# A change to a kernel

A Trainium2 kernel in raw Bass for eight cores. Each change is traced through the code before it is run; then its result is given, and at the end why.

## The inputs

From the reference program:

~~~python
D_MODEL = 1024
BATCH = 4
SEQ = 8192
DEPTH = 2
DEC_BATCH = 8
DEC_SEQ = 32
PAST_LEN = 1024
CHUNK = 64
EPS = 1e-6
N_HEADS = 16
N_KV_HEADS = 2
GROUP = N_HEADS // N_KV_HEADS
HEAD_DIM = 64
WINDOW = 128
WINDOW_CHUNKS = WINDOW // CHUNK
ATTN_WIDTH = N_HEADS * HEAD_DIM
KV_WIDTH = N_KV_HEADS * HEAD_DIM
POOL_WINDOWS = (2, 4, 8, 16)
POOL_GROUPS = 4
POOL_GROUP_WIDTH = D_MODEL // 8
POOL_WIDTH = POOL_GROUPS * POOL_GROUP_WIDTH
POOL_STATE = 16 - 1
SGU_LEN = 128
SGU_GROUPS = 4
SGU_GROUP_WIDTH = D_MODEL // 8
SGU_WIDTH = SGU_GROUPS * SGU_GROUP_WIDTH
N_BRANCH = 3
Q_END = ATTN_WIDTH
K_END = Q_END + KV_WIDTH
V_END = K_END + KV_WIDTH
POOL_END = V_END + POOL_WIDTH
SU_END = POOL_END + SGU_WIDTH
SV_END = SU_END + SGU_WIDTH
N_IN = SV_END + N_BRANCH * D_MODEL
IN_SPLITS = (Q_END, K_END, V_END, POOL_END, SU_END, SV_END)
D_FF = 2816
CONV_W = 3
kernel_name = "chunk_causal_hybrid_gated_encoder_step"
def setup_inputs(seed: int = 0) -> dict:
    key = jax.random.key(seed)
    ks = jax.random.split(key, 28)
    def nrm(k, shape, scale):
        return jax.random.normal(k, shape, jnp.float32) * scale
    win_cache = min(WINDOW, PAST_LEN)
    return {
        "x_prompt": nrm(ks[0], (BATCH, SEQ, D_MODEL), 1.0),
        "x_sample": nrm(ks[1], (DEC_BATCH, DEC_SEQ, D_MODEL), 1.0),
        "c_prompt": nrm(ks[2], (BATCH, D_MODEL), 1.0),
        "c_sample": nrm(ks[3], (DEC_BATCH, D_MODEL), 1.0),
        "cache_k_win": nrm(ks[4], (DEPTH, DEC_BATCH, win_cache, N_KV_HEADS, HEAD_DIM), 1.0),
        "cache_v_win": nrm(ks[5], (DEPTH, DEC_BATCH, win_cache, N_KV_HEADS, HEAD_DIM), 1.0),
        "state_pool": nrm(ks[6], (DEPTH, DEC_BATCH, POOL_STATE, POOL_WIDTH), 1.0),
        "state_ffn_conv": nrm(ks[7], (DEPTH, DEC_BATCH, CONV_W - 1, D_FF), 1.0),
        "norm1_g": 1.0 + nrm(ks[8], (DEPTH, D_MODEL), 0.05),
        "norm2_g": 1.0 + nrm(ks[9], (DEPTH, D_MODEL), 0.05),
        "w_ada": nrm(ks[10], (DEPTH, D_MODEL, 6 * D_MODEL), 0.5 * D_MODEL ** -0.5),
        "b_ada": nrm(ks[11], (DEPTH, 6 * D_MODEL), 0.02),
        "w_in": nrm(ks[12], (DEPTH, D_MODEL, N_IN), D_MODEL ** -0.5),
        "attn_sink": nrm(ks[13], (DEPTH, N_HEADS), 0.5),
        "w_o_attn": nrm(ks[14], (DEPTH, ATTN_WIDTH, D_MODEL), ATTN_WIDTH ** -0.5),
        "pool_w": nrm(ks[15], (DEPTH, POOL_GROUPS, POOL_GROUP_WIDTH, POOL_GROUP_WIDTH), POOL_GROUP_WIDTH ** -0.5),
        "pool_scale": 1.0 + nrm(ks[16], (DEPTH, POOL_WIDTH), 0.1),
        "w_o_pool": nrm(ks[17], (DEPTH, POOL_WIDTH, D_MODEL), POOL_WIDTH ** -0.5),
        "sgu_norm_g": 1.0 + nrm(ks[18], (DEPTH, SGU_WIDTH), 0.05),
        "sgu_w": nrm(ks[19], (DEPTH, SGU_GROUPS, SGU_LEN, SGU_LEN), SGU_LEN ** -0.5),
        "sgu_b": 1.0 + nrm(ks[20], (DEPTH, SGU_GROUPS, SGU_LEN), 0.1),
        "w_o_sgu": nrm(ks[21], (DEPTH, SGU_WIDTH, D_MODEL), SGU_WIDTH ** -0.5),
        "w_out": nrm(ks[22], (DEPTH, D_MODEL, D_MODEL), D_MODEL ** -0.5),
        "ffn_w_up": nrm(ks[23], (DEPTH, D_MODEL, 2 * D_FF), D_MODEL ** -0.5),
        "ffn_conv_w": nrm(ks[24], (DEPTH, CONV_W, D_FF), CONV_W ** -0.5),
        "ffn_conv_b": nrm(ks[25], (DEPTH, D_FF), 0.02),
        "ffn_w_down": nrm(ks[26], (DEPTH, D_FF, D_MODEL), D_FF ** -0.5),
        "final_norm_g": 1.0 + nrm(ks[27], (D_MODEL,), 0.05),
    }
~~~

## The kernel

This version passes the check below. Parts that the changes do not touch are left out, as marked.

~~~python
import numpy as np
from contextlib import ExitStack
import concourse.bass as bass
import concourse.mybir as mybir
from concourse.bass_utils import run_bass_kernel_spmd
F32 = mybir.dt.float32
BF16 = mybir.dt.bfloat16
AF = mybir.ActivationFunctionType
ALU = mybir.AluOpType
D = 1024
KT = 8
DFF = 2816
FT = 22
EPS = 1e-6
HALO = 384
HALF = 4096
NTOK = HALO + HALF
NTILES = 9
NBUF = 4
S_N1G, S_N2G, S_PSC, S_CW, S_CB, S_BADA, S_SINK, S_SNG, S_SGB = 0, 8, 16, 20, 86, 108, 156, 172, 176
NS = 688
KINDS = ([("sv", 0, 4096), ("q", 0, 4096), ("q", 1, 4096), ("kv", 0, 2048), ("pu", 0, 4096), ("su", 0, 4096)]
         + [("gate", i, 3072) for i in range(8)] + [("wo", i, 4096) for i in range(4)] + [("wout", i, 4096) for i in range(2)]
         + [("up", i, 4096) for i in range(11)] + [("down", i, 2816) for i in range(8)])
ROW = {k[:2]: n for n, k in enumerate(KINDS)}
WIDTH = {k[:2]: k[2] for k in KINDS}
ITEMS = [(0, 0)]
# ... lines 28 to 30 left out
NI = len(ITEMS)
IDX = {it: i for i, it in enumerate(ITEMS)}
class Sig:
    def __init__(self, name):
        self.name, self.h, self.n, self.at = name, None, 0, {}
    def up(self, key, by):
        self.n += by
        self.at[key] = self.n
        return by
class Banks:
    def __init__(self):
        self.full = [Sig("full%d" % b) for b in range(8)]
        self.free = [Sig("free%d" % b) for b in range(8)]
        self.again()
    def again(self):
        self.turn, self.bank, self.before, self.tenants, self.now = 0, {}, {}, [[] for _ in range(8)], [None] * 8
    def take(self, key, b=None, wide=1):
        if b is None:
            b = self.turn % 8
            self.turn += 1
        self.bank[key] = b
        self.before[key] = [k for k in self.now[b:b + wide] if k is not None]
        self.now[b:b + wide] = [key] * wide
        self.tenants[b].append(key)
        return b
    def count(self, lets):
        for b in range(8):
            n = 0
            for key in self.tenants[b]:
                n += lets[key]
                self.free[b].at[key] = n
class Ins:
    def __init__(self, raw, lets):
        self.raw, self.lets = raw, lets
    def then_inc(self, sig, key, by=1):
        if sig.name[:4] == "free":
            self.lets[key] = self.lets.get(key, 0) + 1
        else:
            sig.up(key, by)
        if self.raw is not None:
            self.raw.then_inc(sig.h, by)
class Eng:
    def __init__(self, raw, lets):
        self.raw, self.lets, self.met = raw, lets, {}
    def wait_ge(self, sig, key):
        if self.raw is None:
            return
        v = sig.at[key]
        if self.met.get(sig.name, 0) < v:
            self.met[sig.name] = v
            self.raw.wait_ge(sig.h, v)
    def matmul(self, out, l, r, start, stop):
        return Ins(self.raw and self.raw.matmul(out, lhsT=l, rhs=r, start=start, stop=stop), self.lets)
    def activation(self, **kw):
        return Ins(self.raw and self.raw.activation(**kw), self.lets)
    def tensor_tensor(self, **kw):
        return Ins(self.raw and self.raw.tensor_tensor(**kw), self.lets)
    def scalar_tensor_tensor(self, **kw):
        return Ins(self.raw and self.raw.scalar_tensor_tensor(**kw), self.lets)
    def tensor_scalar(self, **kw):
        return Ins(self.raw and self.raw.tensor_scalar(**kw), self.lets)
    def tensor_copy(self, **kw):
        return Ins(self.raw and self.raw.tensor_copy(**kw), self.lets)
    def reciprocal(self, out, in_):
        return Ins(self.raw and self.raw.reciprocal(out, in_), self.lets)
    def memset(self, ap, v):
        return Ins(self.raw and self.raw.memset(ap, v), self.lets)
    def dma_start(self, **kw):
        return Ins(self.raw and self.raw.dma_start(**kw), self.lets)
class Seg:
    def __init__(self, kind, c0, n, r):
        self.kind, self.c0, self.n, self.r = kind, c0, n, r
        self.cs = slice(c0, c0 + n)
def prompt_cols(t):
    return HALO if t == 0 else 512
def cols(t):
    return HALO + 32 if t == 0 else 512
def first(i, what):
    t, l = ITEMS[i]
    if t:
        return 0
    return {"in": (0, 128), "mix": (128, 256), "ff": (128, HALO - 32), "y": (HALO, HALO)}[what][l]
def segs(i, what):
    t, c0 = ITEMS[i][0], first(i, what)
    out = [Seg("P", c0, prompt_cols(t) - c0, 0)]
    return out + ([Seg("S", HALO, 32, 1)] if t == 0 else [])
def span(i, what):
    return slice(first(i, what), cols(ITEMS[i][0]))
def blocks(i):
    t = ITEMS[i][0]
    out = [(c // 128, c, 128) for c in range(first(i, "mix"), prompt_cols(t), 128)]
    return out + ([(HALO // 128, HALO, 32)] if t == 0 else [])
def key_blocks(i):
    t = ITEMS[i][0]
    return range(first(i, "in") // 128, prompt_cols(t) // 128)
def steps(i):
    return [(c0, n, hh) for _, c0, n in blocks(i) for hh in range(2)]
def early(j, m):
    if j == NI - 1:
        return range(8) if m == 2 else range(0)
    return (range(0, 3), range(3, 6), range(6, 8), range(0))[m]
def ada_after(i, kind, g):
    if i == 0 and kind == "gate":
        return 0, 4 + g
    if i == 0 and kind == "up":
        return 1, g
    if i == 1 and (kind, g) == ("gate", 0):
        return 1, 11
    return None
def build_program():
    nc = bass.Bass("TRN2", target_bir_lowering=False)
    st = ExitStack()
    def din(name, shape):
        return nc.dram_tensor(name, list(shape), F32, kind="ExternalInput").ap()
    def dout(name, shape):
        return nc.dram_tensor(name, list(shape), F32, kind="ExternalOutput").ap()
# ... lines 147 to 178 left out
    def sb(name, shape, dt):
        return st.enter_context(nc.sbuf_tensor("sb_" + name, list(shape), dt))
    XT = [sb("xT%d" % i, [128, KT, 512], F32) for i in range(3)]
    HT = [sb("hT%d" % i, [128, KT, 512], BF16) for i in range(2)]
    qT = sb("qT", [128, KT, 512], BF16)
    yaT = sb("yaT", [128, KT, 512], BF16)
    Gf = sb("G", [128, 24 * 256], F32)
    G = Gf[:].bitcast(BF16).rearrange("p (f c) -> p f c", c=512)
    puTb = Gf[:, 2048:2048 + 4 * 528].rearrange("p (g c) -> p g c", c=528)
    wtmp = [Gf[:, 4160 + 528 * i:4160 + 528 * (i + 1)] for i in range(2)]
    KK = [sb("KK%d" % l, [128, 128 + 512], BF16) for l in range(2)]
    VV = [sb("VV%d" % l, [128, 5, 2, 66], BF16) for l in range(2)]
# ... lines 191 to 198 left out
    vn = sb("vn", [128, 4, 512], BF16)
# ... lines 200 to 214 left out
    ones_bf = sb("ones_bf", [128, 128], BF16)
# ... lines 216 to 227 left out
    P = [Pf[g][:].bitcast(BF16) for g in range(2)]
    yn = [sb("yn%d" % i, [128, 512], BF16) for i in range(2)]
    den = [sb("den%d" % i, [128, 8], F32) for i in range(2)]
    psum = st.enter_context(nc.psum_tensor("ps", [128, 8, 512], F32))
    sguw_f = acc[0][:, :].rearrange("p (g i) -> p g i", g=4)
    sgumask = acc[1][:, 0:128]
    ps = Banks()
    lets = {}
    W = [Sig("w%d" % i) for i in range(NBUF)]
    XIN = [Sig("x_in%d" % i) for i in range(3)]
    OUT = [Sig("out%d" % i) for i in range(2)]
    LD, LDS, LDG, LDC, SGW, SNGR, YOUT = [Sig(n) for n in (
        "loads", "state_loads", "cast_loads", "cache_rows", "sguw_in", "sngr_in", "y_out")]
    SC, SQ, RSTD, H, RS, SSQ, LN, AB, ACC0, GELU, PUIN, ES = [Sig(n) for n in (
        "silu_c", "squares", "rstd", "h", "rs4", "ss4", "act_step", "ab", "acc0", "gelu_a", "pool_state_in", "exp_sink")]
    INIT, MOD, NT, FIN, SQF, DT, VN, SS0, PU, SGU, PM, M, APV, ACC, ROWS, STEP = [Sig(n) for n in (
        "constants", "mod", "norm_tmp", "y_rows", "squares_f", "d", "vn", "ss4_zero", "pool_kept", "sgu", "p_masked",
        "merged", "a_kept", "acc", "rows", "dve_step")]
    signals = (W + XIN + OUT + ps.full + ps.free + [LD, LDS, LDG, LDC, SGW, SNGR, YOUT, SC, SQ, RSTD, H, RS, SSQ, LN, AB, ACC0, GELU, PUIN,
               ES, INIT, MOD, NT, FIN, SQF, DT, VN, SS0, PU, SGU, PM, M, APV, ACC, ROWS, STEP])
    for s in signals:
        s.h = st.enter_context(nc.semaphore("s_" + s.name))
    def evicted(key):
        return ps.free[ps.bank[key]], key
    groups = [("ada", 0, g) for g in range(4)]
    def queue(i, kind, n):
        for g in range(n):
            groups.append((i, kind, g))
            if ada_after(i, kind, g):
                groups.append(("ada",) + ada_after(i, kind, g))
    def queue_in(i):
        for kind, n in (("q", 2), ("kv", 1), ("pu", 1), ("su", 1)):
            queue(i, kind, n)
    queue(0, "sv", 1)
    queue_in(0)
# ... lines 263 to 278 left out
    def pe_program(e):
        def bank(key, b=None, wide=1):
            b = ps.take(key, b, wide)
            for k in ps.before[key]:
                e.wait_ge(*evicted(k))
            return psum[:, b, :], ps.full[b]
        def group(key, k):
            n = place[key]
            e.wait_ge(W[n % NBUF], n)
            return wbuf[n % NBUF][:, 0:WIDTH[key[1:]]].rearrange("p (k c) -> p k c", k=k)
        def done(gkey, said):
            used[place[gkey]] = said
            after = ada_after(*gkey)
            if after:
                mod_group(*after)
        def mod_group(l, g):
            key = ("ada", l, g)
            n = place[key]
            e.wait_ge(W[n % NBUF], n)
            wv = wbuf[n % NBUF][:].rearrange("p (k c) -> p k c", k=8)
            pb, full = bank(key)
            e.wait_ge(SC, 0)
            for f4 in range(4):
                for k in range(KT):
                    ins = e.matmul(pb[:, 2 * f4:2 * f4 + 2], wv[:, k, f4 * 128:(f4 + 1) * 128], scT[:, k, :], k == 0, k == KT - 1)
            ins.then_inc(full, key)
            used[place[key]] = (full, key)
        def norm(i, w, b=None):
            what = {1: "in", 2: "ff", "f": "y"}[w]
            key, cs = (i, "n", w), span(i, what)
            pb, full = bank(key, b)
            e.wait_ge(INIT, "ones")
            for k in range(KT):
                if w == "f":
                    e.wait_ge(SQF, (i, k))
                    src = G if i < NI - 1 else HT[0]
                else:
                    e.wait_ge(SQ, (i, w, k))
                    src = HT[i % 2]
                ins = e.matmul(pb[:, cs], ones_bf[:], src[:, k, cs], k == 0, k == KT - 1)
            ins.then_inc(full, key)
        def proj(i, key, wv, col0, what, w):
            pb, full = bank(key)
            cs = span(i, what)
            for k in range(KT):
                e.wait_ge(H, (i, w, k))
                ins = e.matmul(pb[:, cs], wv[:, k, col0:col0 + 128], HT[i % 2][:, k, cs], k == 0, k == KT - 1)
            ins.then_inc(full, key)
            return full, key
        def rows(i, key, c0, n, wv, cs):
            pb, full = bank(key)
            for k in range(KT):
                ins = e.matmul(pb[0:n, 0:cs.stop - cs.start], HT[i % 2][:, k, c0:c0 + n], wv[:, k, cs], k == 0, k == KT - 1)
            ins.then_inc(full, key)
            return full, key
        def gate_rows(j):
            wv = group((j, "sv", 0), 8)
            for k in range(KT):
                e.wait_ge(H, (j, 1, k))
            for b, c0, n in blocks(j):
                said = rows(j, (j, "sv", b), c0, n, wv, slice(0, 512))
            done((j, "sv", 0), said)
        def project(j):
            if j < NI:
                t, l = ITEMS[j]
                sample, last = t == 0, t == NTILES - 1
                nP = prompt_cols(t)
                for gq in range(2):
                    wv = group((j, "q", gq), 8)
                    for f4 in range(4):
                        said = proj(j, (j, "q", gq * 4 + f4), wv, f4 * 128, "mix", 1)
                    done((j, "q", gq), said)
            if j >= 1:
                norm(j - 1, 2)
            if j >= 2 and ITEMS[j - 2][1] == 1:
                norm(j - 2, "f")
            if j < NI:
                wv = group((j, "kv", 0), 8)
                said = proj(j, (j, "k"), wv, 0, "in", 1)
                pb, full = bank((j, "v"))
                for b in key_blocks(j):
                    for k in range(KT):
                        ins = e.matmul(pb[:, b * 128:(b + 1) * 128], HT[j % 2][:, k, b * 128:(b + 1) * 128], wv[:, k, 128:256],
                                       k == 0, k == KT - 1)
                ins.then_inc(full, (j, "v"))
                said = full, (j, "v")
                if sample or last:
                    said = rows(j, (j, "kvrows"), HALO if sample else nP - 128, 32 if sample else 128, wv, slice(0, 256))
                done((j, "kv", 0), said)
                wv = group((j, "pu", 0), 8)
                for g4 in range(4):
                    said = proj(j, (j, "pu", g4), wv, g4 * 128, "in", 1)
                if sample or last:
                    said = rows(j, (j, "purows"), HALO if sample else nP - 32, 32, wv, slice(0, 512))
                done((j, "pu", 0), said)
                wv = group((j, "su", 0), 8)
                for g4 in range(4):
                    said = proj(j, (j, "su", g4), wv, g4 * 128, "mix", 1)
                done((j, "su", 0), said)
        def pool_map(j, gi, b=None):
            t, l = ITEMS[j]
            cs = span(j, "mix")
            e.wait_ge(LDG, "all")
            pb, full = bank((j, "pool", gi), b)
            e.wait_ge(DT, (j, gi))
            if t == 0:
                e.wait_ge(DT, (j, "s", gi))
            e.matmul(pb[:, cs], poolw[l][:, gi, :], dT[:, gi, cs], True, True).then_inc(full, (j, "pool", gi))
        def gate_sum(j, g4, b=None):
            l = ITEMS[j][1]
            e.wait_ge(INIT, ("sguw", 1))
            e.wait_ge(VN, (j, blocks(j)[-1][0]))
            pb, full = bank((j, "sgu", g4), b)
            for b, c0, n in blocks(j):
                ins = e.matmul(pb[:, c0:c0 + n], vn[0:n, b, g4 * 128:(g4 + 1) * 128], sguw[l][0:n, g4, 0:n], True, True)
            ins.then_inc(full, (j, "sgu", g4))
        def merge(i):
            l = ITEMS[i][1]
            cs = span(i, "mix")
            ps.turn = 1
            for m in range(4):
# ... lines 400 to 404 left out
                if m == 0:
                    e.wait_ge(*evicted((i, "pool", 3)))
                    e.wait_ge(SGU, (i, 3))
                    e.wait_ge(*evicted((i, "t", len(steps(i)) - 1)))
                wb = group((i, "wo", m), 1)[:, 0, :]
# ... lines 410 to 434 left out
        def up(i):
            t, l = ITEMS[i]
            ps.turn = 8 - (55 if t in (0, NTILES - 1) else 44) % 8
            for j in range(11):
                wv = group((i, "up", j), 8)
                for fi in range(2):
                    proj(i, (i, "a", 2 * j + fi), wv, fi * 128, "ff", 2)
                    said = proj(i, (i, "b", 2 * j + fi), wv, 256 + fi * 128, "ff", 2)
                if t in (0, NTILES - 1):
                    said = rows(i, (i, "arows", j), HALO if t == 0 else 480, 32, wv, slice(0, 256))
                done((i, "up", j), said)
# ... lines 446 to 474 left out
        def values(j, r):
# ... lines 476 to 478 left out
            for g in range(2):
                e.wait_ge(PM, (j, r, g))
                for x in range(4):
                    for kb in range(2):
# ... lines 483 to 491 left out
        def turn(j, r):
            c0, nq, hh = steps(j)[r]
            pb, full = bank((j, "t", r), 6)
            e.wait_ge(*evicted((j, "o", r)))
            for x in range(4):
                ins = e.matmul(pb[:, x * nq:(x + 1) * nq], yn[r % 2][0:nq, 128 * x:128 * x + 128], ident[0:nq, 0:nq], True, True)
            ins.then_inc(full, (j, "t", r))
        def both(i):
            j = i + 1
            n = len(steps(j)) if j < NI else 0
            if n:
# ... lines 503 to 507 left out
                e.wait_ge(LDG, "all")
                e.wait_ge(INIT, "rest")
            for r in range(max(n, 8 if i >= 0 else 0)):
                if r < n:
# ... lines 512 to 543 left out
    ROWSLOT = {key: n % 2 for n, key in enumerate(outs)}
    def act_program(e):
        def psum_of(key):
            b = ps.bank[key]
            e.wait_ge(ps.full[b], key)
            return psum[:, b, :], ps.free[b]
        def x_ready(i, w, k):
            t, l = ITEMS[i]
            if w == 2:
                e.wait_ge(*evicted((i, "out", k)))
            elif l == 0:
                e.wait_ge(XIN[t % 3], t)
            else:
                e.wait_ge(*evicted((IDX[t, 0], "down", k)))
        def square(i, w, k):
            cs = span(i, "in" if w == 1 else "ff")
            x_ready(i, w, k)
            e.activation(out=HT[i % 2][:, k, cs], in_=XT[ITEMS[i][0] % 3][:, k, cs], func=AF.Square).then_inc(SQ, (i, w, k))
        def root(i, w):
            cs = span(i, {1: "in", 2: "ff", "f": "y"}[w])
            r, key = rstd[w == 2], (i, "n", w)
            pb, free = psum_of(key)
            done = [f for f in range(i - 2 if w == 1 else i) if ITEMS[f][1] == 1]
            if w != 2 and done:
                e.wait_ge(FIN, (done[-1], 7))
            e.activation(out=r[:, cs], in_=pb[:, cs], func=AF.Ln, bias=epsb[:, 0:1], scale=1.0 / D).then_inc(free, key)
            e.wait_ge(free, key)
            e.activation(out=r[:, cs], in_=r[:, cs], func=AF.Exp, scale=-0.5).then_inc(RSTD, (i, w))
        def shift(i, w, k):
            l = ITEMS[i][1]
            e.wait_ge(MOD, (l, "A" if w == 1 else "B"))
            e.wait_ge(NT, (i, w, k))
            for sg in segs(i, "in" if w == 1 else "ff"):
                ins = e.activation(out=HT[i % 2][:, k, sg.cs], in_=acc[k % 4][:, sg.cs], func=AF.Identity,
                                   bias=modT[l][:, (0 if w == 1 else 24) + k, sg.r:sg.r + 1])
            ins.then_inc(H, (i, w, k))
        def project(j):
            if j < NI:
                t, l = ITEMS[j]
                nP, sample = prompt_cols(t), t == 0
                e.wait_ge(SS0, j)
            places = blocks(j) if j < NI else []
            for b, c0, n in places:
                pb, free = psum_of((j, "sv", b))
                e.activation(out=acc[b][0:n, :], in_=pb[0:n, :], func=AF.Gelu_apprx_tanh).then_inc(free, (j, "sv", b))
                e.wait_ge(free, (j, "sv", b))
                e.activation(out=vn[0:n, b, :], in_=acc[b][0:n, :], func=AF.Square, accum_out=ss4[0:n, b:b + 1]).then_inc(SSQ, (j, b))
            if j >= 1:
                for k in range(KT):
                    square(j - 1, 2, k)
            if j < NI:
                cs = span(j, "mix")
                for f in range(KT):
                    pb, free = psum_of((j, "q", f))
                    e.activation(out=qT[:, f, cs], in_=pb[:, cs], func=AF.Copy, scale=0.125).then_inc(free, (j, "q", f))
                e.wait_ge(SSQ, (j, places[-1][0]))
                e.activation(out=rs4[:, 0:4], in_=ss4[:, 0:4], func=AF.Ln, bias=epsb[:, 0:1], scale=1.0 / 512).then_inc(LN, (j, "rs"))
                e.wait_ge(LN, (j, "rs"))
                e.activation(out=rs4[:, 0:4], in_=rs4[:, 0:4], func=AF.Exp, scale=-0.5).then_inc(RS, j)
            if j >= 1:
                root(j - 1, 2)
            if j >= 2 and ITEMS[j - 2][1] == 1:
                root(j - 2, "f")
            if j < NI:
                if t:
                    e.wait_ge(PU, IDX[t - 1, l])
                else:
                    e.wait_ge(INIT, "rest")
                    e.wait_ge(LDS, "all")
                if j >= 1:
                    e.wait_ge(M, (j - 1, 7))
                e.activation(out=puTb[:, :, 0:16], in_=pust[l][:], func=AF.Copy).then_inc(PUIN, j)
            for s in range(4):
                if j >= 1:
                    shift(j - 1, 2, 2 * s)
                    shift(j - 1, 2, 2 * s + 1)
                if j < NI:
                    pb, free = psum_of((j, "pu", s))
                    ki = first(j, "in")
                    ins = e.activation(out=puTb[:, s, 16 + ki:16 + nP], in_=pb[:, ki:nP], func=AF.Copy)
                    if sample:
                        ins = e.activation(out=puTs[l][:, s, 16:48], in_=pb[:, HALO:HALO + 32], func=AF.Copy)
                    ins.then_inc(free, (j, "pu", s))
            if j < NI:
                for g4 in range(4):
                    pb, free = psum_of((j, "su", g4))
                    e.activation(out=uuT[:, g4, cs], in_=pb[:, cs], func=AF.Gelu_apprx_tanh).then_inc(free, (j, "su", g4))
        def pooled(j, gi):
            l = ITEMS[j][1]
            cs = span(j, "mix")
            pb, free = psum_of((j, "pool", gi))
            e.activation(out=dT[:, gi, cs], in_=pb[:, cs], func=AF.Copy, scale=sm[l][:, S_PSC + gi:S_PSC + gi + 1]).then_inc(
                free, (j, "pool", gi))
# ... lines 637 to 651 left out
        def up(i):
# ... lines 653 to 657 left out
            def gelu(f):
                for sg in parts:
                    e.wait_ge(ACC, (i, f, sg.kind))
                    ins = e.activation(out=acc[f % 4][:, sg.cs], in_=acc[f % 4][:, sg.cs], func=AF.Gelu_apprx_tanh, bias=cb[:, f:f + 1])
                ins.then_inc(GELU, (i, f))
            e.wait_ge(M, (i, 7))
            if i + 1 < NI:
                e.wait_ge(VN, (i + 1, blocks(i + 1)[-1][0]))
            for f in range(FT):
                if f >= 2:
                    e.wait_ge(ACC, (i, f - 2, parts[-1].kind))
                if f >= 4:
                    e.wait_ge(*evicted((i, "b", f - 4)))
                pa, free = psum_of((i, "a", f))
                if f == 0 and t:
                    e.wait_ge(APV, (IDX[t - 1, l], FT - 1))
                for sg in parts:
                    a0 = 0 if sg.kind == "P" else 388
# ... lines 676 to 708 left out
        def turned(j, r):
            c0, nq, hh = steps(j)[r]
            pb, free = psum_of((j, "t", r))
            e.activation(out=yaT[:, 4 * hh:4 * hh + 4, c0:c0 + nq], in_=pb[:, 0:4 * nq].rearrange("p (x q) -> p x q", x=4),
                         func=AF.Copy).then_inc(free, (j, "t", r))
        def both(i):
            j = i + 1
            n = len(steps(j)) if j < NI else 0
            left = list(range(KT)) if i + 2 < NI - 1 else []
            for r in range(max(n, 8 if i >= 0 else 0)):
                if r < n:
                    exps(j, r)
                if n and i >= 0 and r < 4:
                    pooled(j, r)
                if 1 <= r <= n:
                    turned(j, r - 1)
                while left and left[0] < (r if i == 0 else 2 * r):
                    square(i + 2, 1, left.pop(0))
            for k in left:
                square(i + 2, 1, k)
            if n and n == max(n, 8 if i >= 0 else 0):
                turned(j, n - 1)
            if i + 2 < NI - 1:
                root(i + 2, 1)
        e.wait_ge(LD, "all")
        e.activation(out=scT[:], in_=cT[:], func=AF.Silu).then_inc(SC, 0)
        for l in range(2):
            e.activation(out=es[l][:], in_=sm[l][:, S_SINK:S_SINK + 16], func=AF.Exp).then_inc(ES, l)
        e.wait_ge(INIT, "ones")
        for k in range(KT):
            square(0, 1, k)
        root(0, 1)
        for k in range(KT):
            shift(0, 1, k)
        project(0)
# ... lines 744 to 752 left out
    def dve_program(e):
        step = [0]
        def settle(ins):
            ins.then_inc(STEP, step[0])
            e.wait_ge(STEP, step[0])
            step[0] += 1
        def psum_of(key):
            b = ps.bank[key]
            e.wait_ge(ps.full[b], key)
            return psum[:, b, :], ps.free[b]
        def scaled(i, w, k):
            t, l = ITEMS[i]
            e.wait_ge(RSTD, (i, w))
            if k >= 4:
                e.wait_ge(H, (i, w, k - 4))
            for sg in segs(i, "in" if w == 1 else "ff"):
                ins = e.scalar_tensor_tensor(out=acc[k % 4][:, sg.cs], in0=XT[t % 3][:, k, sg.cs], scalar=(s1 if w == 1 else s2)[l][:, k, sg.r:sg.r + 1],
                                             in1=rstd[w == 2][:, sg.cs], op0=ALU.mult, op1=ALU.mult)
            ins.then_inc(NT, (i, w, k))
        def squares_f(i):
            t, cs = ITEMS[i][0], span(i, "y")
            out = G if i < NI - 1 else HT[0]
            if i + 1 < NI:
                e.wait_ge(M, (i + 1, 7))
            for k in range(KT):
                e.wait_ge(*evicted((i, "down", k)))
                e.tensor_tensor(out=out[:, k, cs], in0=XT[t % 3][:, k, cs], in1=XT[t % 3][:, k, cs], op=ALU.mult).then_inc(SQF, (i, k))
        def final(i):
            t, cs = ITEMS[i][0], span(i, "y")
            e.wait_ge(RSTD, (i, "f"))
            for k in range(KT):
                e.scalar_tensor_tensor(out=XT[t % 3][:, k, cs], in0=XT[t % 3][:, k, cs], scalar=fng[:, k:k + 1], in1=rstd[0][:, cs],
                                       op0=ALU.mult, op1=ALU.mult).then_inc(FIN, (i, k))
        def row_slot(key):
            n = outs.index(key)
            if n >= 2:
                e.wait_ge(OUT[n % 2], outs[n - 2])
            return rowb[n % 2]
        def leave(key, n, width):
            pb, free = psum_of(key)
            slot = row_slot(key)
            e.tensor_copy(out=slot[0:n, 0:width], in_=pb[0:n, 0:width]).then_inc(free, key)
        def mod(l, g):
            pb, free = psum_of(("ada", l, g))
            bada = sm[l][:, S_BADA + 4 * g:S_BADA + 4 * g + 4]
            ins = e.tensor_tensor(out=modT[l][:, 4 * g:4 * g + 4, :], in0=pb[:, 0:8].rearrange("p (f r) -> p f r", r=2),
                                  in1=bada.unsqueeze(2).to_broadcast([128, 4, 2]), op=ALU.add)
            ins.then_inc(free, ("ada", l, g))
            if g == 3:
                e.wait_ge(free, ("ada", l, g))
                n1g = sm[l][:, S_N1G:S_N1G + 8].unsqueeze(2).to_broadcast([128, 8, 2])
                e.scalar_tensor_tensor(out=s1[l][:], in0=modT[l][:, 8:16, :], scalar=1.0, in1=n1g, op0=ALU.add,
                                       op1=ALU.mult).then_inc(MOD, (l, "A"))
                e.wait_ge(MOD, (l, "A"))
            if g == 11:
                e.wait_ge(free, ("ada", l, g))
                n2g = sm[l][:, S_N2G:S_N2G + 8].unsqueeze(2).to_broadcast([128, 8, 2])
                e.scalar_tensor_tensor(out=s2[l][:], in0=modT[l][:, 32:40, :], scalar=1.0, in1=n2g, op0=ALU.add, op1=ALU.mult)
                e.tensor_scalar(out=g1h[l][:], in0=modT[l][:, 16:24, :], scalar1=0.5, scalar2=None, op0=ALU.mult).then_inc(MOD, (l, "B"))
                e.wait_ge(MOD, (l, "B"))
        def after(i, kind, g):
            m = ada_after(i, kind, g)
            if m:
                mod(*m)
        def windows(key, buf, n, c0, lo, head):
            for gi, w in enumerate((2, 4, 8, 16)):
                u = cur = buf[:, gi, :]
                at, width, turn = lo, 1, 0
                while width < w:
                    nb = wtmp[turn]
                    turn ^= 1
                    at += width
                    settle(e.tensor_tensor(out=nb[:, at:16 + n], in0=cur[:, at:16 + n], in1=cur[:, at - width:16 + n - width], op=ALU.add))
                    cur = nb
                    width *= 2
                ins = e.scalar_tensor_tensor(out=dT[:, gi, c0 + lo:c0 + n], in0=cur[:, 16 + lo:16 + n], scalar=1.0 / w, in1=u[:, 16 + lo:16 + n],
                                             op0=ALU.mult, op1=ALU.subtract)
                if head:
                    tb = wtmp[turn]
                    settle(ins)
                    settle(e.tensor_tensor(out=tb[:, 0:16], in0=cur[:, 16:32], in1=poolinv[:, gi, :], op=ALU.mult))
                    ins = e.tensor_tensor(out=dT[:, gi, c0:c0 + 16], in0=tb[:, 0:16], in1=u[:, 16:32], op=ALU.subtract)
                ins.then_inc(DT, key + (gi,))
                e.wait_ge(DT, key + (gi,))
        def zero_sums(j):
            if j:
                e.wait_ge(RS, j - 1)
            e.memset(ss4[:], 0.0).then_inc(SS0, j)
        def project(j):
            if j >= 2 and ITEMS[j - 2][1] == 1:
                squares_f(j - 2)
            if j < NI:
                t, l = ITEMS[j]
                nP, sample, last = prompt_cols(t), t == 0, t == NTILES - 1
                if t:
                    jp = IDX[t - 1, l]
                    n0 = prompt_cols(t - 1)
                    e.wait_ge(*evicted((jp, "k")))
                    e.wait_ge(*evicted((jp, "v")))
                    e.tensor_copy(out=KK[l][:, 0:128], in_=KK[l][:, n0:n0 + 128])
                    if t == 1:
                        settle(e.tensor_scalar(out=VV[l][:, 0, :, :], in0=VV[l][:, n0 // 128, :, :], scalar1=coremask[:, 0:1], scalar2=None,
                                               op0=ALU.mult))
                    else:
                        settle(e.tensor_copy(out=VV[l][:, 0, :, :], in_=VV[l][:, n0 // 128, :, :]))
                e.wait_ge(RS, j)
                for b, c0, n in blocks(j):
                    e.tensor_scalar(out=vn[0:n, b, :], in0=acc[b][0:n, :], scalar1=rs4[0:n, b:b + 1], scalar2=None,
                                    op0=ALU.mult).then_inc(VN, (j, b))
                if sample:
                    slot = row_slot((j, "osgu"))
                    b = blocks(j)[-1][0]
                    e.wait_ge(SNGR, l)
                    e.scalar_tensor_tensor(out=slot[0:32, :], in0=acc[b][0:32, :], scalar=rs4[0:32, b:b + 1], in1=sngr[:, :], op0=ALU.mult,
                                           op1=ALU.mult).then_inc(ROWS, (j, "osgu"))
                    e.wait_ge(ROWS, (j, "osgu"))
                e.wait_ge(VN, (j, blocks(j)[-1][0]))
            if j >= 1:
                for k in range(KT):
                    scaled(j - 1, 2, k)
            if j < NI:
# ... lines 874 to 894 left out
                else:
                    ins = e.tensor_copy(out=pust[l][:], in_=puTb[:, :, nP:nP + 16])
                ins.then_inc(PU, j)
                windows((j,), puTb, nP, 0, first(j, "mix"), t == 1)
                if sample:
# ... lines 900 to 902 left out
        def gate_sum(j, g4):
# ... lines 904 to 913 left out
            if t == 0:
                ins = e.scalar_tensor_tensor(out=out[:, HALO:HALO + 32], in0=pb[:, HALO:HALO + 32], scalar=gain, in1=sgb[:, g4, 0:32],
                                             op0=ALU.mult, op1=ALU.add)
            ins.then_inc(free, (j, "sgu", g4))
            e.wait_ge(free, (j, "sgu", g4))
            e.wait_ge(*evicted((j, "su", g4)))
            e.tensor_tensor(out=uuT[:, g4, cs], in0=out[:, cs], in1=uuT[:, g4, cs], op=ALU.mult).then_inc(SGU, (j, g4))
        def merge(i):
            t, l = ITEMS[i]
# ... lines 923 to 925 left out
            for m in range(4):
                for dt_ in (2 * m, 2 * m + 1):
                    after(i, "gate", dt_)
                for dt_ in (2 * m, 2 * m + 1):
                    t1, t2 = ab[0], ab[1]
                    if dt_:
                        e.wait_ge(M, (i, dt_ - 1))
                    for what, br, out in (("oa", 0, t1), ("op", 1, t2)):
                        pb, free = psum_of((i, what, dt_))
                        e.wait_ge(*evicted((i, "gate", br, dt_)))
                        e.scalar_tensor_tensor(out=out[:, cs], in0=G[:, 8 * br + dt_, cs], scalar=1.0, in1=pb[:, cs], op0=ALU.add,
                                               op1=ALU.mult).then_inc(free, (i, what, dt_))
                    e.wait_ge(free, (i, "op", dt_))
                    settle(e.tensor_tensor(out=t1[:, cs], in0=t1[:, cs], in1=t2[:, cs], op=ALU.add))
                    pb, free = psum_of((i, "og", dt_))
                    e.wait_ge(*evicted((i, "gate", 2, dt_)))
                    e.scalar_tensor_tensor(out=t2[:, cs], in0=G[:, 16 + dt_, cs], scalar=1.0, in1=pb[:, cs], op0=ALU.add,
                                           op1=ALU.mult).then_inc(free, (i, "og", dt_))
                    e.wait_ge(free, (i, "og", dt_))
                    e.tensor_tensor(out=qT[:, dt_, cs], in0=t1[:, cs], in1=t2[:, cs], op=ALU.add).then_inc(M, (i, dt_))
                if i + 1 < NI:
                    for k in early(i + 1, m):
                        scaled(i + 1, 1, k)
            for dt_ in range(KT):
                pb, free = psum_of((i, "out", dt_))
                for sg in segs(i, "mix"):
                    ins = e.scalar_tensor_tensor(out=XT[t % 3][:, dt_, sg.cs], in0=pb[:, sg.cs], scalar=g1h[l][:, dt_, sg.r:sg.r + 1],
                                                 in1=XT[t % 3][:, dt_, sg.cs], op0=ALU.mult, op1=ALU.add)
                ins.then_inc(free, (i, "out", dt_))
        def up(i):
            t, l = ITEMS[i]
            cw = sm[l][:, S_CW:S_CW + 66].rearrange("p (f j) -> p f j", j=3)
            cs, parts, soon = span(i, "ff"), segs(i, "ff"), t in (0, NTILES - 1)
            def times_b(f):
                pb, free = psum_of((i, "b", f))
                e.wait_ge(GELU, (i, f))
                e.tensor_tensor(out=G[:, f, cs], in0=acc[f % 4][:, cs], in1=pb[:, cs], op=ALU.mult).then_inc(free, (i, "b", f))
            for f in range(FT):
                for sg in parts:
# ... lines 965 to 967 left out
                    if sg.kind == "P":
                        if t == 0:
                            e.tensor_scalar(out=aprev[l][:, f, :], in0=a[:, sg.n:sg.n + 2], scalar1=coremask[:, 0:1], scalar2=None,
                                            op0=ALU.mult).then_inc(APV, (i, f))
                        else:
                            e.tensor_copy(out=aprev[l][:, f, :], in_=a[:, sg.n:sg.n + 2]).then_inc(APV, (i, f))
                    settle(e.scalar_tensor_tensor(out=av, in0=a[:, 1:1 + sg.n], scalar=cw[:, f, 1:2], in1=av, op0=ALU.mult, op1=ALU.add))
                    e.scalar_tensor_tensor(out=av, in0=a[:, 2:2 + sg.n], scalar=cw[:, f, 2:3], in1=av, op0=ALU.mult,
                                           op1=ALU.add).then_inc(ACC, (i, f, sg.kind))
                if soon:
                    times_b(f)
# ... lines 979 to 986 left out
        def mask(j, r):
            c0, nq, hh = steps(j)[r]
            for g in range(2):
# ... lines 990 to 993 left out
                else:
                    for kb, nk in ((0, 128), (1, 32)):
                        pv = P[g][0:nk, 512 * kb:512 * kb + 4 * nq].rearrange("p (x q) -> p x q", x=4)
                        ins = e.tensor_tensor(out=pv, in0=pv, in1=ev[0:nk, 512 * kb:512 * kb + 512].rearrange("p (x q) -> p x q", x=4)[:, :, 0:nq],
                                              op=ALU.mult)
                ins.then_inc(PM, (j, r, g))
        def divide(j, r):
            l = ITEMS[j][1]
            c0, nq, hh = steps(j)[r]
            key = (j, "o", r)
            e.wait_ge(ps.full[4], key)
            if r >= 2:
                e.wait_ge(ps.full[6], (j, "t", r - 2))
            o = psum[0:nq, 4:6, 0:260].rearrange("p g (x c) -> p g x c", c=65)
            dv = den[r % 2][0:nq, :].rearrange("p (g x) -> p g x", g=2)
            ev = es[l][0:nq, :].rearrange("p (g h x) -> p g h x", g=2, h=2)[:, :, hh, :]
            settle(e.tensor_tensor(out=dv, in0=o[:, :, :, 64], in1=ev, op=ALU.add))
            settle(e.reciprocal(den[r % 2][0:nq, :], den[r % 2][0:nq, :]))
            e.tensor_tensor(out=yn[r % 2][0:nq, :].rearrange("p (x g d) -> p g x d", x=4, g=2), in0=o[:, :, :, 0:64],
                            in1=dv.unsqueeze(3).to_broadcast([nq, 2, 4, 64]), op=ALU.mult).then_inc(ps.free[4], key)
        def both(i):
            j = i + 1
            n = len(steps(j)) if j < NI else 0
            for r in range(max(n, 8 if i >= 0 else 0)):
                if r < n:
                    mask(j, r)
                if n and i >= 0 and 4 <= r < 8:
                    gate_sum(j, r - 4)
                if i >= 0 and r < 8:
                    t, l = ITEMS[i]
                    pb, free = psum_of((i, "down", r))
                    for sg in segs(i, "ff"):
                        ins = e.scalar_tensor_tensor(out=XT[t % 3][:, r, sg.cs], in0=pb[:, sg.cs], scalar=modT[l][:, 40 + r, sg.r:sg.r + 1],
                                                     in1=XT[t % 3][:, r, sg.cs], op0=ALU.mult, op1=ALU.add)
                    ins.then_inc(free, (i, "down", r))
                if r < n:
                    divide(j, r)
        for l in range(2):
            e.memset(puTs[l][:, :, 0:1], 0.0).then_inc(INIT, ("puts", l))
        e.memset(epsb[:], EPS)
        e.memset(ones_bf[:], 1.0).then_inc(INIT, "ones")
        for l in range(2):
            settle(e.memset(VV[l][:], 1.0))
            e.memset(VV[l][:, 0, :, :], 0.0)
            e.memset(VVc[l][:, :, 64:66], 1.0)
            e.memset(aprev[l][:], 0.0)
            e.memset(pust[l][:], 0.0)
            e.memset(KK[l][:, 0:128], 0.0)
        e.memset(VVs[:], 1.0).then_inc(INIT, "rest")
        e.wait_ge(INIT, "rest")
        e.wait_ge(LD, "all")
        e.wait_ge(LDG, "all")
        for l in range(2):
            e.wait_ge(SGW, l)
            e.wait_ge(ES, l)
            for g in range(4):
                ins = e.tensor_tensor(out=sguw[l][:, g, :], in0=sguw_f[:, g, :], in1=sgumask, op=ALU.mult)
            ins.then_inc(INIT, ("sguw", l))
        for g in range(4):
            mod(0, g)
        for k in range(KT):
            scaled(0, 1, k)
        zero_sums(0)
        project(0)
        for g4 in range(4):
            gate_sum(0, g4)
        both(-1)
        for i in range(NI):
            merge(i)
            project(i + 1)
            up(i)
            both(i)
        squares_f(NI - 1)
        final(NI - 1)
    def pool_program(e):
        def load(n):
            key = groups[n]
            slot = wbuf[n % NBUF]
            if n >= NBUF:
                e.wait_ge(*used[n - NBUF])
            if key[0] == "ada":
                e.dma_start(out=slot[:, :], in_=wada_d[key[1], key[2]]).then_inc(W[n % NBUF], n, 16)
            else:
                width = WIDTH[key[1:]]
                e.dma_start(out=slot[:, 0:width], in_=wl_d[ITEMS[key[0]][1], ROW[key[1:]]][:, 0:width]).then_inc(W[n % NBUF], n, 16)
# ... lines 1079 to 1088 left out
    def sp_program(e):
        xview = xTp.rearrange("(k p) t -> p k t", p=128)
        def load_x(t):
            if t == 0:
                e.dma_start(out=XT[0][:, :, 0:HALO], in_=xview[:, :, 0:HALO]).then_inc(XIN[0], "halo", 16)
                e.dma_start(out=XT[0][:, :, HALO:HALO + 32], in_=xTs.rearrange("(k p) t -> p k t", p=128)).then_inc(XIN[0], 0, 16)
            else:
                c0 = HALO + (t - 1) * 512
                e.dma_start(out=XT[t % 3][:, :, 0:512], in_=xview[:, :, c0:c0 + 512]).then_inc(XIN[t % 3], t, 16)
        def store_y(i):
            t = ITEMS[i][0]
            e.wait_ge(FIN, (i, 7))
            if t == 0:
                e.dma_start(out=ysT_d.rearrange("(k p) t -> p k t", p=128), in_=XT[0][:, :, HALO:HALO + 32]).then_inc(YOUT, t, 16)
            else:
                c0 = (t - 1) * 512
                e.dma_start(out=yT_d.rearrange("(k p) t -> p k t", p=128)[:, :, c0:c0 + 512], in_=XT[t % 3][:, :, 0:512]).then_inc(
                    YOUT, t, 16)
        def store(key):
# ... lines 1108 to 1110 left out
            if what == "osgu":
                e.wait_ge(ROWS, key)
                e.dma_start(out=osgu_d[l], in_=slot[0:32, :]).then_inc(o, key, 16)
                return
# ... lines 1115 to 1134 left out
        for l in range(2):
            e.wait_ge(INIT, ("puts", l))
            e.dma_start(out=puTs[l][:, :, 1:16], in_=spoolT_d[l]).then_inc(LDS, ("p", l), 16)
            e.dma_start(out=aprev_s[l][:], in_=sconvT_d[l]).then_inc(LDS, "all", 16)
        for l in range(2):
            e.dma_start(out=oks_d[l, 0:96, :], in_=cktok_d[l, 32:128, :]).then_inc(LDC, ("k", l), 16)
            e.dma_start(out=ovs_d[l, 0:96, :], in_=cvtok_d[l, 32:128, :]).then_inc(LDC, "all", 16)
        e.wait_ge(INIT, ("sguw", 0))
        e.dma_start(out=sguw_f, in_=sguwT_d[1]).then_inc(SGW, 1, 16)
        load_x(1)
        load_x(2)
        for key in outs:
            if key[0] == 0 and key[1] != "arows":
                store(key)
        e.wait_ge(ROWS, (0, "osgu"))
        e.dma_start(out=sngr[:], in_=sngr_d[1]).then_inc(SNGR, 1, 16)
        for j in range(1, NI + 1):
# ... lines 1152 to 1166 left out
        for n in range(2):
            e.wait_ge(OUT[n], max(OUT[n].at, key=OUT[n].at.get))
    def walk(raws):
        ps.again()
        for s in signals:
            s.n = 0
        for program, raw in zip((pe_program, dve_program, act_program, pool_program, sp_program), raws):
            program(Eng(raw, lets))
# ... lines 1175 to 1187 left out
def _km(W, k, ncols):
    c = W.shape[1]
    out = np.zeros((128, k, ncols), np.float32)
    out[:, :, :c] = W.reshape(k, 128, c).transpose(1, 0, 2)
    return out.reshape(128, k * ncols)
# ... lines 1193 to 1228 left out
def _pk(v, k):
    return np.asarray(v, np.float32).reshape(k, 128).T
# ... lines 1231 to 1258 left out
_CACHE = {}
def kernel(**inp):
# ... lines 1261 to 1279 left out
    for c in range(8):
        b, half = c // 2, c % 2
        S = half * HALF
# ... lines 1283 to 1337 left out
~~~

## The check

Each version is built for the chip and then run in the instruction-level simulator with its race detector on. The run must end, and the outputs must be finite and agree with the reference within bounds. A version can fail by a data race, a semaphore race, a deadlock, NaN or inf, wrong values, a read of memory that it has not written, or a refusal by the build. The simulator fills memory that was never written with NaN and refuses most reads of bytes that still belong to an earlier tile.

## Change 1, to the kernel above

~~~diff
--- before.py
+++ after.py
@@ -240,11 +240,11 @@
         "loads", "state_loads", "cast_loads", "cache_rows", "sguw_in", "sngr_in", "y_out")]
     SC, SQ, RSTD, H, RS, SSQ, LN, AB, ACC0, GELU, PUIN, ES = [Sig(n) for n in (
         "silu_c", "squares", "rstd", "h", "rs4", "ss4", "act_step", "ab", "acc0", "gelu_a", "pool_state_in", "exp_sink")]
-    INIT, MOD, NT, FIN, SQF, DT, VN, SS0, PU, SGU, PM, M, APV, ACC, ROWS, STEP = [Sig(n) for n in (
-        "constants", "mod", "norm_tmp", "y_rows", "squares_f", "d", "vn", "ss4_zero", "pool_kept", "sgu", "p_masked",
+    INIT, PRE, MOD, NT, FIN, SQF, DT, VN, SS0, PU, SGU, PM, M, APV, ACC, ROWS, STEP = [Sig(n) for n in (
+        "constants", "squares_added", "mod", "norm_tmp", "y_rows", "squares_f", "d", "vn", "ss4_zero", "pool_kept", "sgu", "p_masked",
         "merged", "a_kept", "acc", "rows", "dve_step")]
     signals = (W + XIN + OUT + ps.full + ps.free + [LD, LDS, LDG, LDC, SGW, SNGR, YOUT, SC, SQ, RSTD, H, RS, SSQ, LN, AB, ACC0, GELU, PUIN,
-               ES, INIT, MOD, NT, FIN, SQF, DT, VN, SS0, PU, SGU, PM, M, APV, ACC, ROWS, STEP])
+               ES, INIT, PRE, MOD, NT, FIN, SQF, DT, VN, SS0, PU, SGU, PM, M, APV, ACC, ROWS, STEP])
     for s in signals:
         s.h = st.enter_context(nc.semaphore("s_" + s.name))
     def evicted(key):
@@ -308,14 +308,15 @@
             key, cs = (i, "n", w), span(i, what)
             pb, full = bank(key, b)
             e.wait_ge(INIT, "ones")
-            for k in range(KT):
-                if w == "f":
+            if key == (NI - 1, "n", "f"):
+                for k in range(KT):
                     e.wait_ge(SQF, (i, k))
-                    src = G if i < NI - 1 else HT[0]
-                else:
-                    e.wait_ge(SQ, (i, w, k))
-                    src = HT[i % 2]
-                ins = e.matmul(pb[:, cs], ones_bf[:], src[:, k, cs], k == 0, k == KT - 1)
+                    ins = e.matmul(pb[:, cs], ones_bf[:], HT[0][:, k, cs], k == 0, k == KT - 1)
+            else:
+                e.wait_ge(PRE, key)
+                src = G if w == "f" else HT[i % 2]
+                for k in range(2):
+                    ins = e.matmul(pb[:, cs], ones_bf[:], src[:, k, cs], k == 0, k == 1)
             ins.then_inc(full, key)
         def proj(i, key, wv, col0, what, w):
             pb, full = bank(key)
@@ -722,10 +723,8 @@
                     pooled(j, r)
                 if 1 <= r <= n:
                     turned(j, r - 1)
-                while left and left[0] < (r if i == 0 else 2 * r):
+                while left and (left[0] < (r if i == 0 else 2 * r) or r == max(n, 8 if i >= 0 else 0) - 2):
                     square(i + 2, 1, left.pop(0))
-            for k in left:
-                square(i + 2, 1, k)
             if n and n == max(n, 8 if i >= 0 else 0):
                 turned(j, n - 1)
             if i + 2 < NI - 1:
@@ -769,6 +768,15 @@
                 ins = e.scalar_tensor_tensor(out=acc[k % 4][:, sg.cs], in0=XT[t % 3][:, k, sg.cs], scalar=(s1 if w == 1 else s2)[l][:, k, sg.r:sg.r + 1],
                                              in1=rstd[w == 2][:, sg.cs], op0=ALU.mult, op1=ALU.mult)
             ins.then_inc(NT, (i, w, k))
+        def presum(i, w):
+            cs = span(i, {1: "in", 2: "ff", "f": "y"}[w])
+            src = G if w == "f" else HT[i % 2]
+            if w != "f":
+                e.wait_ge(SQ, (i, w, KT - 1))
+            else:
+                e.wait_ge(SQF, (i, KT - 1))
+            settle(e.tensor_tensor(out=src[:, 0:4, cs], in0=src[:, 0:4, cs], in1=src[:, 4:8, cs], op=ALU.add))
+            e.tensor_tensor(out=src[:, 0:2, cs], in0=src[:, 0:2, cs], in1=src[:, 2:4, cs], op=ALU.add).then_inc(PRE, (i, "n", w))
         def squares_f(i):
             t, cs = ITEMS[i][0], span(i, "y")
             out = G if i < NI - 1 else HT[0]
@@ -839,8 +847,11 @@
                 e.wait_ge(RS, j - 1)
             e.memset(ss4[:], 0.0).then_inc(SS0, j)
         def project(j):
+            if j >= 1:
+                presum(j - 1, 2)
             if j >= 2 and ITEMS[j - 2][1] == 1:
                 squares_f(j - 2)
+                presum(j - 2, "f")
             if j < NI:
                 t, l = ITEMS[j]
                 nP, sample, last = prompt_cols(t), t == 0, t == NTILES - 1
@@ -943,6 +954,8 @@
                                            op1=ALU.mult).then_inc(free, (i, "og", dt_))
                     e.wait_ge(free, (i, "og", dt_))
                     e.tensor_tensor(out=qT[:, dt_, cs], in0=t1[:, cs], in1=t2[:, cs], op=ALU.add).then_inc(M, (i, dt_))
+                if i == NI - 2 and m == 0:
+                    presum(NI - 1, 1)
                 if i + 1 < NI:
                     for k in early(i + 1, m):
                         scaled(i + 1, 1, k)
@@ -1028,6 +1041,8 @@
                     ins.then_inc(free, (i, "down", r))
                 if r < n:
                     divide(j, r)
+                if r == max(n, 8 if i >= 0 else 0) - 2 and i + 2 < NI - 1:
+                    presum(i + 2, 1)
         for l in range(2):
             e.memset(puTs[l][:, :, 0:1], 0.0).then_inc(INIT, ("puts", l))
         e.memset(epsb[:], EPS)
@@ -1051,6 +1066,7 @@
             ins.then_inc(INIT, ("sguw", l))
         for g in range(4):
             mod(0, g)
+        presum(0, 1)
         for k in range(KT):
             scaled(0, 1, k)
         zero_sums(0)
~~~

### Trace

1. Diff inventory.
 - Hunk 1: adds semaphore `PRE` ("squares_added") to the names and to `signals`.
 - Hunk 2: PE `norm` waits `PRE` at `(i,"n",w)` and does 2 matmuls instead of 8. Only `(NI-1,"n","f")` keeps 8 and the `SQF` waits.
 - Hunk 3: ACT `both` emits every remaining `square(i+2,1,k)` at `r == max(n,8)-2`. The drain after the loop goes.
 - Hunk 4: new DVE `presum(i,w)`, which folds 8 planes of `HT[i%2]` or `G` to 4, then to 2, in place, and increments `PRE`.
 - Hunk 5: DVE `project` calls `presum(j-1,2)`, and `presum(j-2,"f")` after `squares_f`.
 - Hunk 6: DVE `merge` calls `presum(NI-1,1)` at `i == NI-2`, `m == 0`.
 - Hunk 7: DVE `both` calls `presum(i+2,1)` at the end of trip `r == max(n,8)-2`.
 - Hunk 8: `presum(0,1)` before `scaled(0,1,k)`.

2. Semaphore bookkeeping. The two name lists gain one entry at the same position: `PRE` follows `INIT`, and "squares_added" follows "constants". `PRE` gets a handle in the `for s in signals` loop. Only DVE increments it, by 1, and `at` stores the running count in DVE program order. One producing engine keeps the count monotone, so no different increment can meet a wait early.

3. Operands of `presum`. For tile 1, `src[:, 0:4, cs]` is [128, 4, 512] bf16 in SBUF and starts at partition 0, as does `src[:, 4:8, cs]`. Both inputs start in the same quadrant, so the held/hang rules of the Trainium skill's VectorE page do not bite. The output coincides exactly with in0, element by element, and does not overlap in1. The skill says `tensor_tensor` has no 2-port mode, so no half-way port writes ahead. Planes 4..7 are read only by the first add, which is followed by `settle`, so the second add sees landed data. Legal.

4. Are planes 0..7 written before `presum(i,1)` reads them, and safe until PE reads? `e.wait_ge(SQ, (i, w, KT - 1))` waits for the count including the eighth square, and ACT is strict FIFO. Afterwards ACT rewrites `HT[i%2]` in `shift`, which waits `NT`. `NT` follows `RSTD`, which follows the norm bank's `full`, which follows `PRE`. So the write-after-read is ordered. Closed by `e.wait_ge(NT, (i, w, k))` in `shift`.

5. Precision: does rounding partial sums to bf16 break values? Each sum of 8 squares is rounded at most twice more, by relative errors near 2^-9, then 128 partitions x 2 planes accumulate in fp32. Errors mostly average out before the reciprocal root. A failure by wrong values is not suggested.

6. Start-up: `presum(0,1)` sits after `mod(0, g)` for g 0..3. ACT's initial `square(0,1,k)` needs `LD`, `INIT` "ones" and `XIN`, all independent of this point in DVE. PE then receives `PRE`. No cycle.

7. `project(j)`, j = 1: DVE begins with `presum(0,2)`, waiting `SQ (0,2,7)`. ACT issues those squares after its sv rows, which wait `SS0, j`. The call site of `zero_sums(1)` is not printed; it could lie in the unseen lines of `merge` or `project`, and only `zero_sums(0)` is visible. The visible code does not show whether it precedes `presum`. ACT's squares otherwise need `evicted((0,"out",k))`, done at the end of DVE `merge(0)`. Nothing fails on the printed lines; this stays open.

8. `project(j)`, "f" norms: DVE issues `presum(j-1,2)`, then `squares_f(j-2)`, then `presum(j-2,"f")`; PE issues `norm(j-1,2)` before `norm(j-2,"f")`. The orders agree. The second settles through `SQF (i, KT - 1)` on the same engine. Closed.

9. Now `both`, first real trip i = 0. The trip count: j = 1. Item 1 is projected in `project(1)` before `up(0)` and `both(0)`, so it cannot be (0,1), whose input needs item 0's `down`. A prompt tile with t > 0 has blocks at 0, 128, 256, 384, and `steps` doubles them: n = 8. So max(n,8) = 8, and the new special trip is r = 6.

10. What is item 2? The `ITEMS` body is partly left out. The printed test `left[0] < (r if i == 0 else 2 * r)` delays square k until k < r only for i = 0. That matches item 2 = (0,1), whose `x_ready` takes the last branch: `e.wait_ge(*evicted((IDX[t, 0], "down", k)))` with `IDX[0,0]` = 0. Item order (0,0), (1,0), (0,1), (2,0), (1,1), ... also explains the exclusion `i + 2 < NI - 1`, since only the final item would again depend on the `down` two items back. Had item 2 been (2,0), only `XIN` would be waited on and the delay would be purposeless.

11. ACT `both(0)`, old schedule: `left` = 0..7. r=1 emits k=0, r=2 emits k=1, a middle trip r=4 emits k=3, r=7 emits k=6, and the loop after it emits k=7. Each square k waits for a `down` evicted by DVE at trip k, one trip earlier. New schedule: at r=6 the extra term is true for every k, so k=5, 6 and 7 are all issued at r=6.

12. DVE `both(0)`: at trip r it evicts `(0,"down",r)`, by `ins.then_inc(free, (i, "down", r))`. At r=6 it masks, does `gate_sum(1,2)`, evicts down 6, divides, then meets `presum(2,1)`, which waits `SQ (2,1,7)`. Down 7 is evicted only at r=7, after `presum` in program order.

13. Does the cycle close? ACT at r=6: `square(2,1,6)` can run, as down 6 was evicted before `presum`. `square(2,1,7)` waits `evicted((0,"down",7))`. Only DVE's trip r=7 increments that. DVE sits at `e.wait_ge(SQ, (2, 1, 7))`, which only the square of k=7 raises. The wait caching in `Eng.met` cannot skip either one, since neither value was reached before. Could PE or a DMA help? Neither increments `SQ` nor that eviction count. ACT and DVE wait on each other for ever, on every schedule.

14. Other trips of `both`. For i = 2, item 4 is (1,1), whose `down` comes from item 1, evicted in `both(1)`; for odd i, item i+2 has l = 0 and needs only `XIN`. Those trips have no such cycle. For i = -1, n = 6 (blocks at 128, 256 and the sample), the special trip is 4, and item 1 needs only `XIN`. That trip passes, so i = 0 is the first failure in `both`.

15. `presum(NI-1,1)` in `merge(NI-2)`: PE's and ACT's placement of that norm lies in left-out lines of `merge`, so its order against m = 0 stays unjudged.

16. Weighing: the bf16 folding, operands and reuse of `HT` and `G` hold. The ACT/DVE cycle in `both(0)`, r = 6, is certain given item 2 = (0,1), which the printed special case supports strongly. Forecast: the run stops in `both(0)` with DVE waiting for the eighth square and ACT waiting for the eighth `down` eviction, a deadlock.

Verdict before the run: it deadlocks (chance of passing: 4 in 100).

### Result

The version deadlocked.

~~~text
DeadlockException: Deadlock detected!
simulate(): machine quiescent with 5 timeline(s) still parked — deadlock:
  Core 0: DVE waits for ACT, ACT waits for DVE.
  Core 0: DVE is stuck at I-30641 (EventSemaphore, just before kernel.py:87): s_squares (Sem133) is 31 and must be >= 32. ACT I-40322 (Activation, kernel.py:85) would add 1, but comes 1 instruction after I-40321, where ACT is stuck; 256 more instructions would add to it.
  Core 0: ACT is stuck at I-40321 (EventSemaphore, just before kernel.py:85): s_free7 (Sem124) is 30 and must be >= 31. DVE I-30656 (TensorScalarPtr, kernel.py:89) would add 1, but comes 15 instructions after I-30641, where DVE is stuck; 408 more instructions would add to it.
  Core 0: SP is stuck at I-48756 (EventSemaphore, just before kernel.py:99): s_rows (Sem159) is 1 and must be >= 2. DVE I-30836 (TensorScalarPtr, kernel.py:89) would add 1, but comes 195 instructions after I-30641, where DVE is stuck.
  Core 0: PE is stuck at I-2935 (EventSemaphore, just before kernel.py:83): s_free4 (Sem121) is 43 and must be >= 44. ACT I-40384 (Activation, kernel.py:85) would add 1, but comes 63 instructions after I-40321, where ACT is stuck; 525 more instructions would add to it.
  Core 0: PL is stuck at I-47391 (EventSemaphore, just before kernel.py:99): s_full3 (Sem112) is 24 and must be >= 25. PE I-2994 (Matmult, kernel.py:83) would add 1, but comes 59 instructions after I-2935, where PE is stuck; 257 more instructions would add to it.
~~~

## Trying a fix

Steps 12 and 13 found it: DVE's `presum(2, 1)` needs s_squares 32, while ACT's eighth square needs s_free7 31, from DVE's eighth `down` eviction, 15 instructions later. For i = 0 both must follow that eviction; folding before `divide` needs nothing from it.

~~~diff
--- before.py
+++ after.py
@@ -724,5 +724,5 @@
                 if 1 <= r <= n:
                     turned(j, r - 1)
-                while left and (left[0] < (r if i == 0 else 2 * r) or r == max(n, 8 if i >= 0 else 0) - 2):
+                while left and (left[0] < (r if i == 0 else 2 * r) or r == max(n, 8 if i >= 0 else 0) - (1 if i == 0 else 2)):
                     square(i + 2, 1, left.pop(0))
             if n and n == max(n, 8 if i >= 0 else 0):
@@ -1040,7 +1040,9 @@
                                                      in1=XT[t % 3][:, r, sg.cs], op0=ALU.mult, op1=ALU.add)
                     ins.then_inc(free, (i, "down", r))
+                if i == 0 and r == 7:
+                    presum(2, 1)
                 if r < n:
                     divide(j, r)
-                if r == max(n, 8 if i >= 0 else 0) - 2 and i + 2 < NI - 1:
+                if i != 0 and r == max(n, 8 if i >= 0 else 0) - 2 and i + 2 < NI - 1:
                     presum(i + 2, 1)
         for l in range(2):
~~~

At r = 7 ACT squares plane 7 after `turned(j, 6)`, once DVE has evicted `down` 7. DVE then folds before `divide(j, 7)`, on which neither that square nor its predecessors depend. Both engines still issue eight squares and one fold. The main risk is the left-out placement of the last item's norm in `merge`, where `presum(NI - 1, 1)` waits after m = 0; a second cycle could show there. Chance of passing: 80 in 100.

The patched version passed the check.

The pass confirms that the cycle in `both(0)` is gone and that no second one shows in `merge(NI - 2)`; the patched version was not run on a chip. The patch cures the fault and keeps the two-plane fold. For i = 0 it gives up the trip-6 fold, and the last `divide` now stands behind both adds. Whether that place is needed rests on left-out PE lines. Neither hunk was tested alone. With ACT's eighth square left at trip 6, it would stand before `exps(1, 7)`, and `mask(1, 7)`, which DVE issues before that eviction, presumably waits for those exponentials in left-out lines.

## Why change 1 failed

The rule that decides the case shows in the message: each engine's stream issues in order, so an engine parked at a wait cannot reach its own later instruction. Before the change no DVE wait on the squares stood in front of the last `down` eviction, and ACT drained the eighth square after the loop.

A chip would hang too: the Trainium skill's page on debugging hangs names unsatisfiable semaphore waits as a cause (not run).

The trace in hindsight. The forecast was right, and by the real cause. Steps 12 and 13 decided it, and the message confirms both halves. Step 5 has one slip, which changes nothing: the fold stops at two planes, so each bf16 sum holds four squares, not 8.

Step 10 inferred that item 2 is `(0,1)` from the special case for i = 0, since the `ITEMS` lines are left out; the stall in this square supports it. Steps 7 and 15 rested on left-out lines. The patched version keeps the `project` and `merge` calls of `presum` unchanged, so its pass settles both doubts, and step 5's on precision, for the simulator.

To carry over. When a wait for a whole batch stands in a loop that feeds the batch, check on every trip where it is reached that each signal which the batch still needs from the waiting engine, directly or through other engines, comes before the wait in that engine's program order.
